# A change to a kernel

A Trainium2 kernel in raw Bass. Each change is traced through the code before it is run; then its result is given, and at the end why.

## The inputs

From the reference program:

~~~python
D_MODEL = 2048
BATCH = 1
SEQ = 256
DEPTH = 2
D_MIX = D_MODEL
HEAD_DIM = 128
N_HEADS_A = 8
N_HEADS_B = 8
D_A = N_HEADS_A * HEAD_DIM
D_B = N_HEADS_B * HEAD_DIM
IDX_HEADS = 16
IDX_DIM = 64
TOPK_MAX = 256
Q_BLOCK = 128
RET_CHUNK = 128
N_BUCKETS = 32
MAX_EXACT = 16
MAX_DISTANCE = 128
ROPE_BASE = 10000.0
EPS = 1e-6
IN_SIZES = (D_A, HEAD_DIM, HEAD_DIM, D_A, IDX_HEADS * IDX_DIM, IDX_DIM, IDX_HEADS, D_B, D_B, D_B, D_B)
N_IN = 2 * D_A + 2 * HEAD_DIM + IDX_HEADS * IDX_DIM + IDX_DIM + IDX_HEADS + 4 * D_B
DEPTH_2 = 1
PLE_DIM = 256
D_CONV = D_MODEL // 2
CONV_K = 3
D_REC = D_MODEL // 2
HG_HEAD_DIM = 128
HG_HEADS = D_REC // HG_HEAD_DIM
HG_VDIM = D_REC // HG_HEADS
CHUNK = 64
LB_FLOOR = 1e-30
IN_SPLITS = [D_CONV, D_CONV, D_CONV, D_CONV,
             D_REC, D_REC, D_REC, D_REC,
             D_MODEL, D_MODEL]
IN_COLS = sum(IN_SPLITS)
_drawn_inputs = setup_inputs
def setup_inputs(seed=0):
    out = dict(first_inputs(seed))
    for name, value in second_inputs(seed + 1).items():
        if name != "x":
            out[name + "_2"] = value
    return out
def setup_inputs(seed=0):
    import zlib
    import numpy as np
    out = dict(_drawn_inputs(seed))
    spreads = {}
    factors = {'q_norm_gain': 8.0,
     'k_norm_gain': 8.0,
     'ret_norm_gain': 4.968,
     'norm_mix_g_2': 4.236,
     'hg_norm_g_2': 64.0,
     'ple_norm_g_2': 64.0,
     'final_norm_g_2': 7.743,
     'p_2': 8.0,
     'w_ple_gate_2': 8.0,
     'w_ple_proj_2': 8.0}
    for name, (base, spread) in spreads.items():
        noise = np.random.default_rng([zlib.crc32(name.encode()), seed]).standard_normal(out[name].shape)
        drawn = base * np.exp(spread * noise) if base else spread * noise
        out[name] = __import__('jax').numpy.asarray(drawn.astype(out[name].dtype))
    for name, factor in factors.items():
        out[name] = (out[name] * factor).astype(out[name].dtype)
    return out
~~~

## The kernel

This version passes the check below. Parts that the changes do not touch are left out, as marked.

~~~python
from contextlib import ExitStack, contextmanager
import math
import numpy as np
import concourse.bass as bass
from concourse import mybir
F32 = mybir.dt.float32
F32R = mybir.dt.float32r
BF16 = mybir.dt.bfloat16
I32 = mybir.dt.int32
U8 = mybir.dt.uint8
ALU = mybir.AluOpType
ACT = mybir.ActivationFunctionType
AX = mybir.AxisListType.X
ds = bass.ds
P = 128
D = 2048
S = 256
M = S // P
KT = D // P
DEPTH = 2
HD = 128
NH = 8
# ... lines 23 to 31 left out
CH = 512
# ... lines 33 to 42 left out
GB = VB + DA
N_IN = GB + DA
NCH = N_IN // CH
TAIL = N_IN - NCH * CH
IN2 = 6 * D
# ... lines 48 to 53 left out
C_EPS = C_NB + 1
# ... lines 55 to 67 left out
KPG = P // NB
# ... lines 69 to 73 left out
FRONT = 3
# ... lines 75 to 77 left out
RAW = 4
FRONT_RAW = RAW + 3
EARLY_HOMES = (4, 3, 0, 1, 2)
HOMES = (5, 6, 1, 2, 4, 3, 0)
# ... lines 82 to 87 stand in the diff
    k = np.zeros((P, C_N), np.float32)
    k[:, C_ID:C_ID + P] = np.eye(P)
    r = np.arange(P)
    k[:, C_MASK:C_MASK + P] = (r[None, :] >= r[:, None])
# ... lines 92 to 113 left out
    def __init__(self, eng, sem, start=0):
        self.eng, self.sem, self.n, self.i, self.per, self.base = eng, sem, start, None, 0, 0
    def next(self, more=1):
        self.n += more
        return self.n + self.base if self.i is None else self.i * self.per + (self.base + self.n)
# ... lines 119 to 135 left out
def build(nc, x, c, positions, rel_bias, norm_gain, w_mod, b_mod, w_in, q_norm_gain, k_norm_gain, ret_norm_gain,
# ... lines 137 to 139 left out
    with ctx:
        def sb(name, shape, dt=F32):
            return ctx.enter_context(nc.sbuf_tensor(name, shape, dt))
        def sem(name):
            return ctx.enter_context(nc.semaphore(name))
        xres = sb("xres", [P, M, D])
        ht_hi = sb("ht_hi", [P, KT, S], F32R)
        ht_lo = sb("ht_lo", [P, KT, S], F32R)
        proj = sb("proj", [P, M, 8192])
        raw = sb("raw", [P, RAW, 4, CH])
        w_hi = sb("w_hi", [P, SPL, 2, CH], F32R)
        w_lo = sb("w_lo", [P, SPL, 2, CH], F32R)
# ... lines 152 to 162 left out
        st = sb("st", [P, 64])
# ... lines 164 to 168 left out
        eps = kst[:, C_EPS:C_EPS + 1]
# ... lines 170 to 197 left out
        def xt(k, n=1):
            return proj[:, k // 8, D + k % 8 * S:D + (k % 8 + n) * S]
# ... lines 200 to 241 left out
        def of_outputs(l):
            return lambda k: None if k < NH else v2("ret_norm_gain", l * NH + k - NH)
        def gains(name):
            return lambda k: v2(name, k)
        acc = ctx.enter_context(nc.psum_tensor("acc", [P, 2, M, CH], F32))
        tps = ctx.enter_context(nc.psum_tensor("tps", [P, 2, CH], F32))
        sps = ctx.enter_context(nc.psum_tensor("sps", [P, 2, CH], F32))
        def key_cols(j):
            return acc[:, j // 2 % 2, j % 2, :]
        def bias_cols(j):
            return sps[:, j // 4 % 2, :]
        gates = nc.dram_tensor("gates", (DEPTH * KT, P), F32, kind="Internal").ap()
        embedded = nc.dram_tensor("embedded", (S, D), F32, kind="Internal").ap()
        p_in = proj[:, :, 2304:2560]
# ... lines 256 to 262 stand in the diff
        s_vec = sem("s_vec")
        s_pos = sem("s_pos")
        s_rb = sem("s_rb")
        vec_turned = sem("vec_turned")
        vec_ready = sem("vec_ready")
# ... lines 268 to 272 left out
        split_used = sem("split_used")
# ... lines 274 to 383 left out
        p_turned = sem("p_turned")
        p_hi = sem("p_hi")
        p_lo = sem("p_lo")
        x_half = sem("x_half")
# ... lines 388 to 397 stand in the diff
        emb_landed = sem("emb_landed")
        fin_g = sem("fin_g")
        s_out = sem("s_out")
        x_rows = x[0].rearrange("(m p) d -> p m d", p=P)
        out_rows = out[0].rearrange("(m p) d -> p m d", p=P)
# ... lines 403 to 468 left out
        def _(sp):
            free = Seen(sp, raw_read)
            def slot_read(t):
                modulation, count = first_slots[t]
                if modulation:
                    sp.wait_ge(mod_read, count)
                else:
                    sp.wait_ge(raw_read, count)
            def slot_free(t):
                if earlier(t) is not None:
                    slot_read(earlier(t))
                elif first_home(t) == RAW + 1:
                    sp.wait_ge(onehot_ready, 24)
                    sp.wait_ge(keys_spread, 24)
                elif first_home(t) == RAW + 2:
                    sp.wait_ge(onehot_used, 24)
# ... lines 485 to 491 left out
            def vector_rows(name, ap, done):
                o, k = V2[name]
                sp.dma_start(xn[o:o + k, 0, 0, :], ap.rearrange("l (k p) -> (l k) p", p=P)).then_inc(done, 16)
            sp.dma_start(kst[:, :], consts).then_inc(s_const, 16)
# ... lines 496 to 498 left out
            sp.dma_start(xres[:, :, :], x_rows).then_inc(s_x, 16)
            sp.dma_start(vcol[0:96, 0:P], b_mod.rearrange("l (k p) -> (l k) p", p=P)).then_inc(s_vec, 16)
            sp.dma_start(vcol[96:128, 0:P], norm_gain.rearrange("l (k p) -> (l k) p", p=P)).then_inc(s_vec, 16)
# ... lines 502 to 506 left out
            sp.dma_start(xn[o:o + k, 0, 0, :], conv_w_2[0].rearrange("t (k p) -> (t k) p", p=P)).then_inc(s_vec, 16)
            for j in range(2, RAW):
                mod_pair(0, j)
            def pieces(src, col, n, width=CH, kts=4):
                for j in range(RAW):
                    sp.wait_ge(raw_read, free.next(2))
                    sp.dma_start(raw[:, j, 0:kts, 0:width], src(j, col, width)).then_inc(raw_landed[j], 16)
            def land_pair(slot, src):
                sp.wait_ge(raw_read, free.next(2))
                sp.dma_start(raw[:, slot, :, :].rearrange("p (k a) n -> p k (a n)", a=2), src).then_inc(raw_landed[slot], 16)
            def land(slot, src, width=CH):
                sp.wait_ge(raw_read, free.next(2))
                sp.dma_start(raw[:, slot, :, 0:width], src).then_inc(raw_landed[slot], 16)
            def first_weights(i, g):
                t = w_t(i, g)
                slot_free(t)
                sp.dma_start(first_raw(t), full(wi[0])(i, CHUNKS[g] * CH, CH)).then_inc(raw_landed[first_home(t)], 16)
# ... lines 524 to 539 left out
            for l in range(DEPTH):
                for k, g in enumerate(CHUNKS + [NCH] + [0, 1, 2, 3]):
                    if l == 0 and k < FRONT:
                        continue
                    rows, mods = PLAN[l][k]
                    w, width = full(wi[l] if k <= NCH else wo[l]), TAIL if g == NCH else CH
                    for j in range(4):
                        if (l, k, j) == (0, FRONT, 0):
                            slot_read(4 * SLOTS - RAW)
                        land(rows[j], w(j, g * CH, width), width)
                        if 2 * j + 1 in mods:
                            n, q, slot = mods[2 * j + 1]
                            land_pair(slot, wm[n // 6][:, 2 * q:2 * q + 2, n % 6 * 2 * CH:(n % 6 + 1) * 2 * CH])
                if l == 0:
                    for j in range(RAW):
                        sp.wait_ge(raw_read, free.next(2))
                        sp.dma_start(raw[:, j, 0:2, :], wp2[:, :, j * CH:(j + 1) * CH]).then_inc(raw_landed[j], 16)
            sp.dma_start(lvm[:, :, :], levels).then_inc(s_levels, 16)
            for col, n in W2_PARTS:
                with loop(sp, n, {free: 8}) as i:
# ... lines 560 to 563 left out
            with loop(sp, 4, {free: 8}) as i:
                pieces(two, i * CH, CH)
            with loop(sp, 4, {free: 8}) as i:
                pieces(full(wo2), i * CH, CH)
# ... lines 568 to 576 stand in the diff
            pe.sem_inc(turned, 2)
            pe.sem_inc(mod_summed, 2)
            pe.sem_inc(qn_turned, 2)
            pe.sem_inc(hg_turned, 1)
# ... lines 581 to 599 left out
                    pe.wait_ge(turn_lo, t_lo.ahead(2))
            def gemm(turns, halves, group, width=CH, side=None, side_per=None, at=None,
                     ready=None, reads=1, by_rows=False):
                assert turns == 1 or not at
# ... lines 604 to 624 stand in the diff
                            if x == len(halves) - 4:
                                last_by_rows(x)
                            continue
                        buf = (x // group + base) % 2
                        if ready and first:
                            ready(x)
                        if x % group == 0:
                            pe.wait_ge(acc_taken, taken.next())
                        pe.wait_ge(raw_read, lo.next(reads))
                        for u, kt in enumerate(kts):
                            for m in range(M):
                                hi_m, lo_m = (a[:, kt, m * P:(m + 1) * P] for a in (ht_hi, ht_lo))
                                start, stop = x % group == 0 and u == 0, x % group == group - 1 and u == len(kts) - 1
                                o = acc[:, buf, m, 0:width]
                                pe.matmul(o, hi_m, w_hi[:, slot, u, 0:width], start=start, stop=False)
                                pe.matmul(o, hi_m, w_lo[:, slot, u, 0:width], start=False, stop=False)
                                mm = pe.matmul(o, lo_m, w_hi[:, slot, u, 0:width], start=False, stop=stop)
                        mm.then_inc(split_used, 1)
# ... lines 643 to 657 left out
                per = {taken: len(halves) // group, lo: len(halves)}
# ... lines 659 to 667 left out
            def chunk_halves(n):
                return [(h % SPL, (2 * h, 2 * h + 1)) for h in range(8)] * n
# ... lines 670 to 711 left out
            def spread_keys(n):
# ... lines 713 to 716 left out
                for e in range(CH // w):
                    at = P * (g0 + e)
                    mm = pe.matmul(key_cols(n)[:, e * w:(e + 1) * w], key_pick[:, at:at + P], b_t, start=True, stop=True)
                mm.then_inc(keys_spread, 1)
            def look_up(n):
# ... lines 722 to 725 left out
                for e in range(CH // w):
                    for m in range(w // P):
                        c = (n % 4 * (CH // w) + e) * KPG * NH + m * S
                        for b in range(3):
                            mm = pe.matmul(bias_cols(n)[:, c:c + KPG * NH], onehot[:, n % 4, e * w + m * P:e * w + (m + 1) * P],
                                           rb_parts[:, b, :], start=b == 0, stop=b == 2)
                mm.then_inc(onehot_used, 1)
            def mod_slot(i, j):
# ... lines 734 to 737 left out
                for u in range(2):
                    c_col = v2("c", 2 * j + u).broadcast_to([P, 32])
                    for b in range(2):
                        g = 32 * (2 * b + u)
                        mm = pe.matmul(tps[g:g + 32, 1, :], c_col, first_raw(t)[:, 2 * u + b, :], start=j == 0, stop=j == 7)
                mm.then_inc(mod_read, 1)
# ... lines 744 to 746 left out
            def pair_sums():
                m_taken.skip(2)
                pe.wait_ge(mod_ready, m_ready.next())
                for j in range(4):
                    mm = pe.matmul(tps[:, 1, 2 * j:2 * j + 2], mrows[:, j * P:(j + 1) * P], picks, start=True, stop=True)
                mm.then_inc(mod_summed, 2)
# ... lines 753 to 761 left out
            def quarter_half(i, g, h, begin=0, end=4):
# ... lines 763 to 767 left out
                slot = (2 * FRONT * i + 2 * g + h) % SPL
                for u, m in [(u, m) for u in range(2) for m in range(M)][begin:end]:
                    kt = 4 * i + 2 * h + u
                    hi_m, lo_m = (t[:, kt, m * P:(m + 1) * P] for t in (ht_hi, ht_lo))
# ... lines 772 to 774 left out
                    mm = pe.matmul(o, lo_m, w_hi[:, slot, u, :], start=False, stop=kt == KT - 1)
                if end == 4:
                    mm.then_inc(split_used, 1)
            def last_quarter_half(h):
                slot = (2 * FRONT * 3 + h) % SPL
                tiles = [(u, m, 12 + 2 * h + u, slice(m * P, (m + 1) * P)) for u in range(2) for m in range(M)]
                pe.wait_ge(hi_ready, 2 * FRONT * 3 + h + 1)
                for u, m, kt, at in tiles:
                    if m == 0:
                        pe.wait_ge(turn_hi, kt + 1)
# ... lines 785 to 790 left out
                for u, m, kt, at in tiles:
                    mm = pe.matmul(acc[:, 0, m, :], ht_lo[:, kt, at], w_hi[:, slot, u, :], start=False, stop=kt == KT - 1)
                mm.then_inc(split_used, 1)
# ... lines 794 to 1016 left out
            def hgrn_scores(w):
# ... lines 1018 to 1033 left out
                for lv in range(3):
                    h = 64 >> lv
                    for m, c0 in enumerate(at):
                        for s0 in range(0, P, 2 * h):
                            for s in range(s0, s0 + h, 32):
                                n, t = min(h, 32), slice(s0 + h, s0 + 2 * h)
                                mm = pe.matmul(region[m][0][s:s + n, t], wk[:, lv, c0 + s:c0 + s + n],
                                               wk[:, lv, c0 + t.start:c0 + t.stop], start=True, stop=True)
                mm.then_inc(hg_a, 1)
# ... lines 1043 to 1092 left out
                            tr = pe.transpose(tps[:, b, m * P:(m + 1) * P], proj[:, m, col:col + P], ident)
                        tr.then_inc(turned, 1)
            def outputs_ready(x):
                if x < 4:
# ... lines 1097 to 1103 stand in the diff
                        conv_turn(b, u=False)
            for col, n in W2_PARTS:
                if col == GATES:
                    gemm(n // 2, chunk_halves(2), 8, side=hgrn,
                         side_per={s: 2 for s in (hin, hsig, hx1, hx2, hat_r, haxr, hyr)})
                elif col == REC:
                    gemm(n // 2, chunk_halves(2), 8, ready=early_ready, side=late_side(x_columns, x_added))
                else:
                    gemm(n // 2, chunk_halves(2), 8)
            for side in (hgrn_end, None, conv_first, conv_second):
                gemm(1, chunk_halves(2), 8, side=side)
            def mixed(p):
                pe.wait_ge(turn_in, t_in.next(2))
            def mixed_columns(k, m):
                return xn[:, k % 2, m, :]
# ... lines 1119 to 1125 stand in the diff
            gemm(1, chunk_halves(2), 8, side=early_side(8, x_columns, x_mixed))
            gemm(1, chunk_halves(2), 8, ready=early_ready, side=late_side(x_columns, x_mixed))
            gemm(1, chunk_halves(2), 8, by_rows=True)
        @block.scalar
        def _(act):
# ... lines 1131 to 1136 left out
            landed = [Seen(act, s, landed_start(4 * SLOTS - RAW + j)) for j, s in enumerate(raw_landed[:RAW])]
            slot_free = Seen(act, split_used)
            results = Seen(act, split_used, SPL)
            groups = [0]
            t_out = Seen(act, turned, 2)
            def link(ins):
                ins.then_inc(act_link, 1)
                act.wait_ge(act_link, linked.next())
            linked = Seen(act, act_link)
            def split(turns, nh, group, width=CH, halves=2, evac=None, side=None, side_per=None, at=None,
                      prior=None, flush=True, turning=None, scales=None):
                gb = nh // group
                base = groups[0] % 2
                groups[0] += turns * gb
                def take(g, b):
                    act.wait_ge(split_used, results.next(group))
                    evac(g, b)
                def body(t, first):
                    for x in range(nh):
                        j = x // halves % RAW
# ... lines 1157 to 1159 left out
                        if x % halves == 0:
                            act.wait_ge(raw_landed[j], landed[j].next(16))
                        act.wait_ge(split_used, slot_free.next())
                        act.activation(w_hi[:, x % SPL, :, 0:width],
                                       raw[:, j, 2 * (x % halves):2 * (x % halves) + 2, 0:width],
                                       ACT.Copy).then_inc(hi_ready, 1)
# ... lines 1166 to 1169 left out
                        if x % group == min(3, group - 1):
                            g = x // group - 1
                            if evac and not (first and x < group):
                                take(t * gb + g, (g + base) % 2)
                        if first and prior and x == 3:
                            last, n = prior
                            act.wait_ge(split_used, results.next(8))
                            last(n, 1 - base)
# ... lines 1178 to 1189 left out
            def turn_tile(k, scale):
                act.wait_ge(turned, t_out.next())
                act.activation(ht_hi[:, k, :], tps[:, k % 2, 0:S], ACT.Copy, scale=scale).then_inc(turn_hi, 1)
            def layer_pair(p, scales):
# ... lines 1194 to 1196 left out
                else:
# ... lines 1198 to 1200 left out
                    for e in range(2):
                        scale, bias = scales(2 * p + e)
                        r = act.activation(h32[:, p % 2, e, :], tps[:, p % 2, e * S:(e + 1) * S], ACT.Identity,
                                           scale=scale, bias=bias)
                    r.then_inc(formed_a, 1)
                    act.wait_ge(formed_a, p // 2 + 1)
                act.activation(ht_hi[:, 2 * p:2 * p + 2, :], h32[:, p % 2, :, :], ACT.Copy).then_inc(turn_hi, 2)
            def early_pair(p, gain=None):
                act.wait_ge(turned, t_out.next(2))
                for e in range(2):
                    k = 2 * p + e
                    act.activation(ht_hi[:, k, :], tps[:, p % 2, e * S:(e + 1) * S], ACT.Copy,
                                   **({"scale": gain(k)} if gain and gain(k) is not None else {})).then_inc(turn_hi, 1)
# ... lines 1214 to 1222 left out
            def row_square(m, g, at):
                act.activation(proj[:, m, at + g * CH:at + (g + 1) * CH], xres[:, m, g * CH:(g + 1) * CH], ACT.Square,
                               accum_out=st[:, 56 + 4 * m + g:57 + 4 * m + g]).then_inc(squares_ready, 1)
# ... lines 1226 to 1228 left out
            def row_root():
                act.wait_ge(row_summed, rsum.next())
                act.activation(st[:, 2:4], st[:, 0:2], ACT.Sqrt, bias=eps, scale=1.0 / D).then_inc(root_ready, 1)
# ... lines 1232 to 1257 left out
            def turned_rows(k):
                act.wait_ge(xt_turned, k // 2 + 1)
                act.activation(xt(k, 2), tps[:, 0, :], ACT.Copy).then_inc(xt_ready, 1)
            def scaled_rows(i):
                if i == 0:
                    act.wait_ge(rstd_ready, 1)
                for m in range(M):
                    act.activation(xs[:, m, i * CH:(i + 1) * CH], xres[:, m, i * CH:(i + 1) * CH], ACT.Copy,
                                   scale=st[:, 22 + m:23 + m]).then_inc(xs_ready, 1)
            def tiles_high(k):
                act.wait_ge(xt_ready, k // 2 + 1)
                act.wait_ge(columns_ready, k // 4 + 1)
                for e in range(2):
                    scale, bias_col = of_layer(0)(k + e)
# ... lines 1272 to 1279 left out
            act.activation(vcol[:, P + KT:P + NV2], tps[:, 0, P + KT:P + NV2], ACT.Copy).then_inc(vec_ready, 1)
            bias_out(3)
            turned_rows(0)
            def first_half(i, g, h):
# ... lines 1284 to 1286 left out
                act.wait_ge(split_used, slot_free.next())
                act.activation(w_hi[:, (2 * FRONT * i + 2 * g + h) % SPL, :, :], first_raw(t)[:, 2 * h:2 * h + 2, :],
                               ACT.Copy).then_inc(hi_ready, 1)
# ... lines 1290 to 1324 left out
            def embedding_out(t, x, first):
                if first and x in (0, 1):
                    for c in (2 * x, 2 * x + 1):
                        if c == 0:
                            act.wait_ge(rstd_ready, 4)
                        act.activation(xl[:, 0, c * CH:(c + 1) * CH], xres[:, 0, c * CH:(c + 1) * CH], ACT.Copy,
                                       scale=st[:, 22:23]).then_inc(rows_scaled[0], 1)
# ... lines 1332 to 1356 left out
            for l in range(DEPTH):
# ... lines 1358 to 1387 left out
                def squares(a, z):
                    act.wait_ge(acc_taken, first_acc + (6 if a else 7))
                    for m in range(M):
                        for h in range(a, z):
                            r = act.activation(sq[:, (h - a) * HD:(h - a + 1) * HD], proj[:, m, h * HD:(h + 1) * HD], ACT.Square,
                                               accum_out=st[:, 4 + 9 * m + h:5 + 9 * m + h])
# ... lines 1394 to 1413 left out
                def heads(t, x, first):
# ... lines 1415 to 1426 left out
                    if n == 7:
                        for b in range(2):
                            act.wait_ge(max_ready, mx.next())
                            act.activation(lg[:, b, 0:P], lg[:, b, 0:P], ACT.Exp, bias=st[:, 44 + 2 * b:45 + 2 * b],
                                           accum_out=st[:, 48 + 2 * b:49 + 2 * b])
                            act.activation(lg[:, b, P:384], lg[:, b, P:384], ACT.Exp, bias=st[:, 45 + 2 * b:46 + 2 * b],
                                           accum_out=st[:, 49 + 2 * b:50 + 2 * b]).then_inc(probs_ready, 1)
                def retention(u):
                    if u % 4 == 0 and 8 <= u <= 20:
                        for b in range(2):
# ... lines 1437 to 1439 left out
                            for m in range(M):
                                q = C_QG + m * NH + 2 * (u // 4 - 2) + b
                                r = act.activation(ro[:, b, m, :], sps[:, b, m * P:(m + 1) * P], ACT.Copy,
                                                   scale=kst[:, q:q + 1])
# ... lines 1444 to 1455 left out
                def up12(g, b):
                    cut = 0 if g else GB - 12 * CH
# ... lines 1458 to 1465 left out
                else:
                    act.wait_ge(split_used, SPL + 6 * FRONT + 2)
                    down6(0, 0)
                def front_end(t, x, first):
                    if x == 1:
                        act.wait_ge(split_used, SPL + 6 * FRONT + 4)
                        down6(1, 1)
                    index_keys(t, x + 8, first)
                def third(g, b):
                    act.activation(proj[:, :, 4 * CH:5 * CH], sps[:, :, :], ACT.Copy).then_inc(acc_taken, 1)
# ... lines 1476 to 1506 left out
                if l == 0:
# ... lines 1508 to 1515 left out
                    act.wait_ge(x_half, 1)
# ... lines 1517 to 1526 left out
            def hgrn_cross():
                act.wait_ge(hg_a, hga.next())
                act.activation(hax, tps[:, 0, 0:P], ACT.Copy).then_inc(hg_axr, 1)
            def hgrn_squares():
                act.wait_ge(hg_o, hgo.next())
                for m in range(M):
                    act.activation(hy[:, m, :], tps[:, 1, S + m * P:S + (m + 1) * P], ACT.Square,
                                   scale=HD ** -0.5, accum_out=st[:, m:m + 1]).then_inc(hg_ss, 1)
# ... lines 1535 to 1538 left out
            def hgrn(t, x, first):
# ... lines 1540 to 1547 left out
                if n == 5:
# ... lines 1549 to 1551 left out
                    act.activation(hqs[c], tps[:, 0, 0:S], ACT.Copy).then_inc(hg_sig, 1)
# ... lines 1553 to 1564 left out
            def first_columns(t, x, first):
                early_tiles(x, None, True, gains("norm_mix_g_2"))
                row_steps(x, lambda g: act.wait_ge(x_ready, xr.next()), 3 * DEPTH + 1)
# ... lines 1568 to 1580 left out
            def conv_in(b):
                act.wait_ge(cv_turned, cvt.next())
                act.activation(ut[:, b, 2:258], tps[:, b, 0:S], ACT.Copy).then_inc(cv_u, 1)
# ... lines 1584 to 1594 left out
            def outputs(t, x, first):
# ... lines 1596 to 1598 left out
                if first and x in (2, 3, 6, 7):
                    for k in range(2) if x == 2 else range(2, 4) if x == 3 else range(2 * x - 8, 2 * x - 6):
                        act.wait_ge(cv_y, 2 + (NH if k < 4 else NH - 4 + k + 1))
                        act.activation(ht_hi[:, NH + k, :], yp[:, k, :], ACT.Copy).then_inc(ya_hi, 1)
            def conv_evac(pair):
                def evac(g, b):
                    col = pair[g]
                    o = cg2[:, :, col:col + CH] if col < BG else proj[:, :, col - BG:col - BG + CH]
                    scaled_by_row(o, b, ACT.Silu if col >= ZA else ACT.Copy)
# ... lines 1608 to 1615 left out
            def last_inputs(t, x, first):
                early_tiles(x, None, True)
                if x == 10:
                    act.dma_start(emb_in, embedded.rearrange("(m p) d -> p m d", p=P)).then_inc(emb_landed, 16)
# ... lines 1620 to 1622 left out
            def end_square(m, g):
                act.activation(proj[:, m, g * CH:(g + 1) * CH], xres[:, m, g * CH:(g + 1) * CH], ACT.Square, scale=D ** -0.5,
                               accum_out=end_sums[:, m, g:g + 1]).then_inc(end_squares, 1)
            def gate_tiles(t, x, first):
                early_tiles(x, None, True, gains("ple_norm_g_2"))
                row_steps(x, lambda g: act.wait_ge(acc_taken, ngroups + 8 + g + 1), 3 * DEPTH + 2)
                if x == 15:
# ... lines 1630 to 1635 stand in the diff
                    act.wait_ge(x_ready, 2 + 8 + x // 8 + 2)
                    for m in range(M):
                        end_square(m, x // 8 + 1)
            gate_first, gate_last = (to_proj(func=ACT.Sigmoid, base=a, rows=True) for a in (0, 2 * CH))
            split(1, 16, 8, evac=gate_first, side=gate_tiles, flush=False)
# ... lines 1641 to 1659 stand in the diff
            dve.sem_inc(mod_taken, 1)
            dve.sem_inc(turn_lo, 2)
            dve.sem_inc(dots_used, 2)
            dve.sem_inc(y_ready, 2)
# ... lines 1664 to 1667 left out
            def link(ins):
                ins.then_inc(dve_link, 1)
                dve.wait_ge(dve_link, linked.next())
            hi = Seen(dve, hi_ready)
            results = Seen(dve, split_used, SPL)
            groups = [0]
            t_hi, t_lo = Seen(dve, turn_hi), Seen(dve, turn_lo)
            def split(turns, nh, group, width=CH, halves=2, evac=None, side=None, side_per=None, at=None,
                      turning=None, scales=None, prior=None, prior_at=3, flush=True):
                gb = nh // group
                base = groups[0] % 2
                groups[0] += turns * gb
                def take(g, b):
                    dve.wait_ge(split_used, results.next(group))
                    evac(g, b)
                def body(t, first):
                    for x in range(nh):
                        j = x // halves % RAW
# ... lines 1686 to 1693 left out
                        dve.tensor_tensor(w_lo[:, x % SPL, :, 0:width],
                                          raw[:, j, 2 * (x % halves):2 * (x % halves) + 2, 0:width],
                                          w_hi[:, x % SPL, :, 0:width].bitcast(F32), ALU.subtract)\
                           .then_inc(raw_read, 2 // halves)
                        own.skip(2 // halves)
# ... lines 1699 to 1702 left out
                        if x % halves == 0:
# ... lines 1704 to 1706 left out
                        if at and x % 8 in mods:
                            n, q, slot = mods[x % 8]
                            mod_piece(n, q, slot)
                        if evac and x % group == min(3, group - 1) and not (first and x < group):
                            g = x // group - 1
                            take(t * gb + g, (g + base) % 2)
                        if first and prior and x == prior_at:
                            last, n, size = prior
                            dve.wait_ge(split_used, results.next(size))
# ... lines 1716 to 1737 left out
            def layer_scaled(p, scales):
                if p % 2:
# ... lines 1740 to 1742 left out
                    for e in range(2):
                        scale, bias = scales(2 * p + e)
# ... lines 1745 to 1783 left out
            for j, edge in enumerate(EDGES[SIGNS:]):
                dve.wait_ge(clip_ready, j + 1)
                dve.scalar_tensor_tensor(bucket, rel, edge, bucket, ALU.is_ge, ALU.add).then_inc(clip_ready, 1)
            def buckets():
                dve.wait_ge(clip_ready, 1 + len(EDGES) - SIGNS)
                dve.wait_ge(sign_used, SIGNS)
                dve.scalar_tensor_tensor(bucket_b, sps[:, 1, 0:384], 0.5, bucket, ALU.mult, ALU.add).then_inc(buckets_ready, 1)
# ... lines 1791 to 1798 left out
            def mod_piece(n, q, slot):
# ... lines 1800 to 1802 left out
                dve.wait_ge(raw_landed[slot], m_land[slot].next(16))
# ... lines 1804 to 1828 left out
            def row_inverse():
                dve.wait_ge(root_ready, root.next())
                dve.reciprocal(st[:, 22:24], st[:, 2:4]).then_inc(rstd_ready, 1)
# ... lines 1832 to 1865 left out
            def columns(i):
                at = slice(4 * i, 4 * i + 4)
                dve.wait_ge(mod_summed, m_sum.next(2))
                dve.tensor_tensor(modc_pairs[:, :, at], tps[:, 1, 0:8].rearrange("p (k a) -> p a k", a=2), b_pairs[:, :, at],
                                  ALU.add).then_inc(mod_taken, 2)
                dve.wait_ge(mod_taken, 1 + 2 * (i + 1))
                dve.scalar_tensor_tensor(acol[:, at], modc[:, KT + 4 * i:KT + 4 * i + 4], 1.0,
                                         v1("norm_gain", 4 * i, 4), ALU.add, ALU.mult).then_inc(columns_ready, 1)
# ... lines 1874 to 2130 left out
            def first_columns(t, x, first):
                early_tiles(x, None, True, gains("norm_mix_g_2"))
                row_steps(x)
# ... lines 2134 to 2257 left out
            for n, side in enumerate((hgrn_end, None, conv_first, conv_second)):
# ... lines 2259 to 2262 left out
            def merge(g, b):
                e = g % 2
                gt = proj[:, :, ds(6144 - e * 2048 + (g - e) * (CH // 2), CH)]
                dve.tensor_tensor(gt, acc[:, b, :, :], gt, ALU.mult).then_inc(acc_taken, 1)
# ... lines 2267 to 2269 left out
            def add_x(g, b):
                xs = xres[:, :, ds(g * CH, CH)]
                dve.tensor_tensor(xs, acc[:, b, :, :], xs, ALU.add).then_inc(acc_taken, 1)
# ... lines 2273 to 2277 left out
            def weighted(g):
                dve.wait_ge(acc_taken, accs.next())
                e, xs = (a[:, :, g * CH:(g + 1) * CH] for a in (emb_in, xres))
                link(dve.tensor_tensor(e, e, proj[:, :, g * CH:(g + 1) * CH], ALU.mult))
                dve.tensor_tensor(xs, xs, e, ALU.add).then_inc(x_ready, 1)
# ... lines 2283 to 2288 left out
                if x == 5 or x == 13:
                    weighted(x // 8 + 1)
            dve.wait_ge(emb_landed, 16)
            split(1, 16, 8, prior=(add_x, 3, 8), side=gate_columns)
# ... lines 2293 to 2310 stand in the diff
            pool.wait_ge(s_const, 16)
            pool.tensor_copy(key_pick.rearrange("p (k b) -> p k b", b=NB), bc(ident, NB)).then_inc(pick_ready, 1)
            linked = Seen(pool, pool_link)
            def link(ins):
                ins.then_inc(pool_link, 1)
                pool.wait_ge(pool_link, linked.next())
# ... lines 2317 to 2341 left out
            for l in range(DEPTH):
# ... lines 2343 to 2354 left out
                rs9 = st[:, 4:22].rearrange("p (m h) -> p m h", m=M)
# ... lines 2356 to 2366 left out
                with loop(pool, 2, {qnf: 4, lbf: 4}) as i:
                    for n in range(4):
# ... lines 2369 to 2373 left out
                        pool.tensor_tensor(lb_s[:, b, :], bias[:, ds(h, 1), :].rearrange("p a k -> p (a k)"), mb,
                                           ALU.add).then_inc(lb_ready, 1)
# ... lines 2376 to 2390 left out
            def hgrn_scale():
                pool.wait_ge(hg_ss, hss.next(2))
                link(pool.tensor_tensor(st[:, 2:4], st[:, 0:2], eps.broadcast_to([P, M]), ALU.add))
                pool.tensor_tensor(st[:, 4:6], st[:, 2:4], kst[:, C_PW:C_PW + 2], ALU.pow).then_inc(hg_rstd, 1)
# ... lines 2395 to 2451 left out
            for m in range(M):
                pool.wait_ge(end_summed, m + 1)
                pool.tensor_tensor(st[:, 22 + m:23 + m], st[:, m:m + 1], kst[:, C_PW:C_PW + 1], ALU.pow).then_inc(rstd_ready, 1)
# ... lines 2455 to 2470 left out
~~~

## The check

Each version is built for the chip and then run in the instruction-level simulator with its race detector on. The run must end, and the outputs must be finite and agree with the reference within bounds. A version can fail by a data race, a semaphore race, a deadlock, NaN or inf, wrong values, a read of memory that it has not written, or a refusal by the build. The simulator fills memory that was never written with NaN and refuses most reads of bytes that still belong to an earlier tile.

## Change 1, to the kernel above

~~~diff
--- before.py
+++ after.py
@@ -82,6 +82,7 @@
 LATE = 13
 SPL = 4
 TURNS = {p + 1: p for p in range(8)}
+LAST = ((0, 0, 0, CH), (1, 1, 0, CH // 2), (2, 1, CH // 2, CH))
 MOD_AFTER = {1: 1, 7: 2, 10: 3, 13: 4, 16: 5, 19: 6, 22: 7}
 LAYER = NCH + 1 + 4 + 4
 def constants():
@@ -256,7 +257,7 @@
         pt_hi, pt_lo = ht_hi[:, 4:6, :], ht_lo[:, 4:6, :]
         emb = proj[:, :, 4096:6144]
         xg = proj[:, :, 2048:2048 + 3 * CH]
-        end_sums = st[:, 44:54].rearrange("p (m g) -> p m g", m=M)
+        end_sums = st[:, 42:54].rearrange("p (m g) -> p m g", m=M)
         emb_in = proj[:, 1, 4096:8192].rearrange("p (m n) -> p m n", m=M)
         s_const = sem("s_const")
         s_x = sem("s_x")
@@ -388,10 +389,11 @@
         formed_a = sem("formed_a")
         formed_d = sem("formed_d")
         gate_ready = sem("gate_ready")
-        rows_done = [sem(f"rows_done{m}") for m in range(M)]
+        act_rows = [sem(f"act_rows{m}") for m in range(M)]
+        dve_rows = [sem(f"dve_rows{m}") for m in range(M)]
         x_scaled = sem("x_scaled")
         rows_scaled = [sem(f"rows_scaled{m}") for m in range(M)]
-        first_rows = sem("first_rows")
+        last_gates = sem("last_gates")
         end_squares = sem("end_squares")
         end_summed = sem("end_summed")
         emb_out = sem("emb_out")
@@ -568,9 +570,16 @@
             with loop(sp, 4, {free: 8}) as i:
                 pieces(full(wg2), i * CH, CH)
             for m in range(M):
-                sp.wait_ge(rows_done[m], 3)
-                sp.dma_start(out_rows[:, m, :], proj[:, m, 0:D]).then_inc(s_out, 16)
-            sp.wait_ge(s_out, 16 * M)
+                def columns(a):
+                    return a.rearrange("p (a b n) -> p a b n", a=2, b=2)
+                sp.wait_ge(dve_rows[m], 1)
+                sp.dma_start(out_rows[:, m, 2 * CH:3 * CH], proj[:, m, 2 * CH:3 * CH]).then_inc(s_out, 16)
+                sp.wait_ge(act_rows[m], 1)
+                sp.dma_start(out_rows[:, m, 0:CH], proj[:, m, 0:CH]).then_inc(s_out, 16)
+                sp.wait_ge(dve_rows[m], 2)
+                sp.wait_ge(act_rows[m], 2)
+                sp.dma_start(columns(out_rows[:, m, :])[:, :, 1, :], columns(proj[:, m, 0:D])[:, :, 1, :]).then_inc(s_out, 16)
+            sp.wait_ge(s_out, 16 * 3 * M)
         @block.tensor
         def _(pe):
             pe.sem_inc(split_used, SPL)
@@ -604,21 +613,18 @@
                 base = taken.n % 2
                 def last_by_rows(n):
                     buf = (n // group + base) % 2
-                    for m in range(M):
+                    for m, cut, end in ((0, 0, width), (1, 0, width // 2), (1, width // 2, width)):
                         for x, (slot, kts) in enumerate(halves[n:]):
                             if m == 0:
                                 pe.wait_ge(raw_read, lo.next(reads))
                             for u, kt in enumerate(kts):
                                 hi_m, lo_m = (a[:, kt, m * P:(m + 1) * P] for a in (ht_hi, ht_lo))
-                                o = acc[:, buf, m, 0:width]
-                                pe.matmul(o, hi_m, w_hi[:, slot, u, 0:width], start=False, stop=False)
-                                pe.matmul(o, hi_m, w_lo[:, slot, u, 0:width], start=False, stop=False)
-                                mm = pe.matmul(o, lo_m, w_hi[:, slot, u, 0:width], start=False,
-                                               stop=x == 3 and u == len(kts) - 1)
-                            if m == 1:
-                                mm.then_inc(split_used, 1)
-                        if m == 0:
-                            mm.then_inc(first_rows, 1)
+                                o = acc[:, buf, m, cut:end]
+                                pe.matmul(o, hi_m, w_hi[:, slot, u, cut:end], start=False, stop=False)
+                                pe.matmul(o, hi_m, w_lo[:, slot, u, cut:end], start=False, stop=False)
+                                mm = pe.matmul(o, lo_m, w_hi[:, slot, u, cut:end], start=False,
+                                               stop=end == width and x == 3 and u == len(kts) - 1)
+                        mm.then_inc(last_gates, 1)
                 def body(t, first):
                     for x, (slot, kts) in enumerate(halves):
                         if by_rows and x >= len(halves) - 4:
@@ -1097,7 +1103,7 @@
                     pe.wait_ge(turn_lo, t_lo.ahead(2) - 6 + 2 * x)
                 else:
                     pe.wait_ge(ya_lo, 2 * x - 6)
-            def last_gates(t, x, first):
+            def early_gates(t, x, first):
                 if first and (x == 1 or x == 3):
                     pe.wait_ge(turn_lo, t_lo.ahead(2))
                     for b in range(2):
@@ -1119,7 +1125,7 @@
             def x_mixed(p):
                 if p in (0, 4, 6):
                     pe.wait_ge(acc_taken, mixed_from + (2 if p == 0 else p // 2 + 1))
-            gemm(3, chunk_halves(1), 4, ready=outputs_ready, side=last_gates)
+            gemm(3, chunk_halves(1), 4, ready=outputs_ready, side=early_gates)
             gemm(1, chunk_halves(1), 4, side=early_side(0, mixed_columns, mixed))
             mixed_from = taken.n + 2
             gemm(1, chunk_halves(2), 8, ready=early_ready, side=late_side(mixed_columns, mixed))
@@ -1630,6 +1636,7 @@
                     act.wait_ge(x_ready, 2 + 8 + 1)
                     for m in range(M):
                         act.activation(end_sums[:, m, 4:5], eps, ACT.Copy).then_inc(end_squares, 1)
+                        act.activation(end_sums[:, m, 5:6], eps, ACT.Copy, scale=0.0).then_inc(end_squares, 1)
                         end_square(m, 0)
             def last_rows(t, x, first):
                 if x == 7 or x == 15:
@@ -1641,19 +1648,28 @@
             split(1, 16, 8, evac=gate_last, side=last_rows, prior=(gate_first, 1), flush=False)
             last = (groups[0] - 1) % 2
             at = slice(3 * CH, 4 * CH)
-            for m in range(M):
-                if m == 0:
-                    act.wait_ge(first_rows, 1)
-                else:
-                    act.wait_ge(split_used, results.next(8))
-                act.activation(proj[:, m, at], acc[:, last, m, :], ACT.Sigmoid, scale=st[:, 22 + m:23 + m])\
-                   .then_inc(gate_ready, 1)
-                act.wait_ge(x_half, 2 + m)
-                end_square(m, 3)
+            def last_gate(n, m, cut, end):
+                act.wait_ge(last_gates, n + 1)
+                act.activation(proj[:, m, 3 * CH + cut:3 * CH + end], acc[:, last, m, cut:end], ACT.Sigmoid,
+                               scale=st[:, 22 + m:23 + m]).then_inc(gate_ready, 1)
+            def last_square(n, m, cut, end):
+                act.wait_ge(x_half, 2 + n)
+                o = slice(3 * CH + cut, 3 * CH + end)
+                act.activation(proj[:, m, o], xres[:, m, o], ACT.Square, scale=D ** -0.5,
+                               accum_out=end_sums[:, m, 3 + 2 * (cut > 0):4 + 2 * (cut > 0)]).then_inc(end_squares, 1)
+            def first_columns(m):
                 act.wait_ge(x_scaled, 2)
                 act.wait_ge(rstd_ready, 3 * DEPTH + 3 + m)
-                act.activation(proj[:, m, 0:2 * CH], xg[:, m, 0:2 * CH], ACT.Copy, scale=st[:, 22 + m:23 + m])\
-                   .then_inc(rows_done[m], 1)
+                for g in range(2):
+                    act.activation(proj[:, m, g * CH:(g + 1) * CH], xg[:, m, g * CH:(g + 1) * CH], ACT.Copy,
+                                   scale=st[:, 22 + m:23 + m]).then_inc(act_rows[m], 1)
+            last_gate(*LAST[0])
+            last_square(*LAST[0])
+            first_columns(0)
+            for part in LAST[1:]:
+                last_gate(*part)
+                last_square(*part)
+            first_columns(1)
         @block.vector
         def _(dve):
             dve.sem_inc(raw_read, 8)
@@ -2293,18 +2309,25 @@
             split(1, 16, 8, side=last_rows)
             at = slice(3 * CH, 4 * CH)
             dve.wait_ge(fin_g, 16)
-            for m in range(M):
-                dve.wait_ge(gate_ready, m + 1)
-                link(dve.tensor_tensor(emb_in[:, m, at], emb_in[:, m, at], proj[:, m, at], ALU.mult))
-                dve.tensor_tensor(xres[:, m, at], xres[:, m, at], emb_in[:, m, at], ALU.add).then_inc(x_half, 1)
-                dve.wait_ge(end_squares, 9 + m)
+            def last_weighted(n, m, cut, end):
+                dve.wait_ge(gate_ready, n + 1)
+                o = slice(3 * CH + cut, 3 * CH + end)
+                link(dve.tensor_tensor(emb_in[:, m, o], emb_in[:, m, o], proj[:, m, o], ALU.mult))
+                dve.tensor_tensor(xres[:, m, o], xres[:, m, o], emb_in[:, m, o], ALU.add).then_inc(x_half, 1)
+            def last_columns(m):
+                dve.wait_ge(end_squares, 11 + 2 * m)
                 dve.tensor_reduce(st[:, m:m + 1], end_sums[:, m, :], AX, ALU.add).then_inc(end_summed, 1)
                 dve.wait_ge(x_scaled, 3)
                 dve.wait_ge(rstd_ready, 3 * DEPTH + 3 + m)
                 dve.tensor_scalar(proj[:, m, 2 * CH:3 * CH], xg[:, m, 2 * CH:3 * CH], st[:, 22 + m:23 + m], None, ALU.mult)\
-                   .then_inc(rows_done[m], 1)
+                   .then_inc(dve_rows[m], 1)
                 dve.scalar_tensor_tensor(proj[:, m, at], xres[:, m, at], st[:, 22 + m:23 + m], proj[:, 0, 4096 + 3 * CH:6144],
-                                         ALU.mult, ALU.mult).then_inc(rows_done[m], 1)
+                                         ALU.mult, ALU.mult).then_inc(dve_rows[m], 1)
+            last_weighted(*LAST[0])
+            last_columns(0)
+            for part in LAST[1:]:
+                last_weighted(*part)
+            last_columns(1)
         @block.gpsimd
         def _(pool):
             pool.sem_inc(x_ready, 2)
~~~

### Trace

1. Diff in order.
- `LAST` adds three parts: (0, m=0, 0:512), (1, m=1, 0:256), (2, m=1, 256:512).
- `end_sums` grows from 5 to 6 columns per m and now covers st 42..53.
- Semaphores: `rows_done` becomes `act_rows` and `dve_rows`, and `first_rows` becomes `last_gates`.
- SP stores three DMAs per m on `s_out`.
- PE `last_by_rows` runs three parts and increments only `last_gates`; the side function is renamed `early_gates`.
- ACT adds a zero into column 5, and its tail is split by part.
- DVE gets the same split in `last_weighted` and `last_columns`.

2. `end_sums`. "(m g)" over 12 columns gives g=6. m=0 is st 42..47, m=1 is st 48..53. `row_square` uses 56..63 and rstd uses 22..23, so neither is hit. Any other uses of 42 and 43 would lie in left-out lines.
Columns per m: 0, 1, 2 come from `end_square`. Column 4 is eps. Column 5 is `ACT.Copy, scale=0.0` of eps, which gives 0. Column 3 or 5 comes from `3 + 2 * (cut > 0)`. For m=0 the part writes column 3 and column 5 stays 0. For m=1, column 3 takes 0:256 and column 5 takes 256:512. All six are written before the reduce.

3. Does the zero in column 5 of m=1 collide with the later `accum_out` there? Both are on ACT, which is strict FIFO. Between them lie ACT's `gate_ready` increments, DVE's waits on them, and ACT's wait on `x_half`, so the overwrite comes much later behind a semaphore chain.

4. `end_squares` counts. At the start there are 3 per m, making 6. x=7 adds 2 and x=15 adds 2, making 10. The last squares bring 11, 12, 13. DVE waits `11 + 2 * m`: 11 for m=0 and 13 for m=1. Exact.

5. `gate_ready` and `x_half`. The old code waited `2 + m` on `x_half`, so it stands at 1 beforehand. New increments give 2, 3, 4 against ACT's `2 + n`. `gate_ready` gives 1, 2, 3 against `n + 1`.
Cycle check: ACT runs gate 0, square 0, then waits for rstd 9. DVE runs weighted 0, reduces after 11, and Pool forms rstd. DVE then stores columns and waits for gate 2, which ACT issues after `first_columns(0)`. No cycle.

6. `split_used` loses its last four increments. Slots for x=12..15 need uses of x=8..11, which still come from the ordinary body. The `gate_last` evac at x=11 needs only its first eight halves. The removed `results.next(8)` was the printed wait for the final four. DVE's closing `split(1, 16, 8, side=last_rows)` has no evac. Nothing printed starves.

7. Names. PE's local function would have hidden the semaphore `last_gates`, but the rename to `early_gates`, with its `side=early_gates`, keeps them apart. ACT's `first_columns(m)` rebinds an older side function whose use was earlier at build time. DVE's `at` is still set before `last_columns`.

8. Stores. The view "p (a b n)" of 2048 columns with a=b=2 has n=512. Index b=1 gives 512:1024 and 1536:2048. The other two DMAs give 1024:1536 and 0:512. The full row is covered once.
Waits: `dve_rows` 1 for 1024:1536, `act_rows` 1 for 0:512, then both at 2. The last wait is 16*3*2 = 96, the full count of six DMAs.

9. SBUF order. `last_square` overwrites the gate only after `x_half`, hence after DVE read it. The final `scalar_tensor_tensor` on `proj[:, m, at]` comes after `end_squares`, hence after the scratch write. Pool rewrites st 23 only after `end_summed` 2, which follows both m=1 gates. The m=1 halves touch disjoint columns of xres, emb_in and proj.

10. PE parts. n=12, and the group starts at x=8 with start=True over the full 512 columns, so start=False in every part accumulates properly. `raw_read` is waited for in the first part only, and all four halves are loaded by then. The m=1 parts reuse the same slots, which nothing refills.

11. PSUM banks. `acc` is [P, 2, M, 512] F32, so each (buf, m) is exactly 2048 bytes, one bank. Part 0 ends, `last_gates`=1, and ACT reads bank (last, 0) while PE goes on in bank (last, 1). These are separate banks, as with the old `first_rows`.
Part 1 ends, `last_gates`=2. ACT's gate reads `acc[:, last, 1, 0:256]` after `wait_ge(last_gates, 2)`. PE continues with part 2, 4 halves * 2 kt * 3 = 24 matmuls into `acc[:, buf, 1, 256:512]`. That is the same bank and the same four quadrants.

12. Is part 2 held back by anything? In `last_by_rows` the only wait is `if m == 0: pe.wait_ge(raw_read, ...)`. Part 2 has m=1, so there is none. ACT waits for 2, not 3, so it is not held until part 2 is done either. ACT's `first_columns(0)` delays the read in time, but no semaphore ties that to PE's end. The Trainium skill's PSUM page says any TensorE write with a ScalarE read in one bank and quadrant collides even on disjoint columns, and that guarding must be by bank.

13. The stop flag. Part 1 never sets stop (end=256), and ACT reads its half while the bank's group is open. The skill allows a synchronised read of a partial sum on hardware, and the values of 0:256 are complete, so this gives no wrong number. On hardware only the bank overlap remains.

14. Weighing. The counters, the stores and the column sums agree. The one fault found is ACT's read of columns 0:256 of bank (last, 1) against PE's unordered writes to 256:512 of that bank. If the detector compares only bytes, or the delay in ACT hides the overlap, the version could pass. The forecast is a PSUM bank conflict reported as a data race.

Verdict before the run: it fails with a data race (chance of passing: 40 in 100).

### Result

The version failed with a data race.

~~~text
PsumBankConflict: PSUM bank conflict (core 0): Activation READ(acc) and the earlier PE WRITE(acc) both use PSUM bank 3, partitions 0-31, and nothing orders them: the earlier instruction is PE instruction #8945 and engine Activation is only synchronized with PE instructions through #8921.
Prior Instruction I-10418 :  PE Matmult out=[dt.float32@acc_set+1792:[[2048, 128], [1, 256]]] in=[dt.float32r@w_hi_set+3840:[[4096, 128], [1, 256]], dt.float32r@ht_lo_set+3968:[[4096, 128], [1, 128]]] start_tensor_calc=False stop_tensor_calc=True tile_size=(128, 128) tile_position=(0, 0)  update:S[last_gates]++1
Current Instruction I-12927 : ACT Activation wait:S[last_gates]>=2 out=[dt.float32@proj_set+9728:[[16384, 128], [1, 256]]] in=[dt.float32@acc_set+1536:[[2048, 128], [1, 256]], 0, dt.float32@st_set+23:[[64, 128], [1, 1]], 0] func=ActivationFunctionType.Sigmoid  update:S[gate_ready]++1
~~~

## Trying a fix

Steps 11 and 12 found it. ACT's read at `acc_set+1536` waits for `last_gates` 2, PE #8921; part 2's closing write, #8945 at `acc_set+1792`, shares bank 3. Both m=1 reads need count 3; m=0 keeps 1, and ACT and DVE keep their halves.

~~~diff
--- before.py
+++ after.py
@@ -1650,5 +1650,5 @@
             at = slice(3 * CH, 4 * CH)
             def last_gate(n, m, cut, end):
-                act.wait_ge(last_gates, n + 1)
+                act.wait_ge(last_gates, 2 * m + 1)
                 act.activation(proj[:, m, 3 * CH + cut:3 * CH + end], acc[:, last, m, cut:end], ACT.Sigmoid,
                                scale=st[:, 22 + m:23 + m]).then_inc(gate_ready, 1)
~~~

The wait becomes 1, 3, 3 for the three parts. PE raises `last_gates` three times and waits for nothing of the tail in between, so 3 is reached and orders all 24 matmuls of part 2 before either m=1 read. Part 0 still reads bank 2 while PE writes bank 3. No other count moves. What remains is a fault hidden so far: a left-out user of st 42 or 43, or a waiter on the four dropped `split_used` increments. Both look unlikely. Chance of passing: 91 in 100.

The patched version passed the check.

The run confirms that ordering both m=1 reads after the third part clears the bank conflict and that no fault that the check reports hid behind it; the patched version was not run on a chip. The patch cures the fault and, with one bank for both halves, adds no needless order. It gives up the m=1 overlap of ACT's first gate with PE's third part, so PE's cut of m=1 into two column parts no longer lets any read start before the last matmul. Another place is the output's home: the two m=1 halves in different banks from the group's first matmul on. `acc`, `tps` and `sps` together fill all eight banks, so one of theirs would have to be free at that point.

## Why change 1 failed

The Trainium skill's PSUM page gives the deciding rule: a TensorE write and a ScalarE read of one bank and quadrant at once collide, disjoint columns included, with status 1004 and mostly wrong data read. Before the change, `act.wait_ge(split_used, results.next(8))` put ACT's m=1 read past every write. On a chip, nothing in the failing version keeps the two apart, so harm is possible whenever they overlap (not run).

The trace in hindsight. The forecast before the first run was right, and steps 11 and 12 decided it. Step 14's doubt, whether the detector compares only bytes or ACT's delay hides the overlap, is settled: the check works by bank and by ordering. Step 2 left any other uses of st columns 42 and 43 to left-out lines. The patched version keeps the diff's sums, stores and counters and passes, which supports steps 2 to 9.

To carry over. When a PSUM result is split so that one engine can read a finished part while TensorE still writes the rest, check that the parts lie in different banks (or at least different quadrants); disjoint columns of one bank are not enough.
